# A change to a kernel

A Trainium2 kernel in raw Bass. Each change is traced through the code before it is run; then its result is given, and at the end why.

## The inputs

From the reference program:

~~~python
D_MODEL = 1024
BATCH = 1
SEQ = 1024
DEPTH = 1
CHUNK = 64
POOL_WIDTH = 1024
POOL_WINDOWS = (2, 4, 8, 16)
POOL_GROUPS = len(POOL_WINDOWS)
POOL_GROUP_WIDTH = POOL_WIDTH // POOL_GROUPS
HGRN_WIDTH = 1024
HGRN_EXPAND = 128
HGRN_HEADS = HGRN_WIDTH // HGRN_EXPAND
HGRN_HEAD_V = HGRN_WIDTH // HGRN_HEADS
MIX_WIDTH = POOL_WIDTH + HGRN_WIDTH
IN_WIDTH = 2 * POOL_WIDTH + 4 * HGRN_WIDTH
EPS = 1e-6
MIX_WIDTH_2 = D_MODEL
HEAD_DIM = 64
ATTN_WIDTH = MIX_WIDTH_2 // 2
ATTN_HEADS = ATTN_WIDTH // HEAD_DIM
SGU_WIDTH = MIX_WIDTH_2 - ATTN_WIDTH
SGU_GROUP_DIM = 64
SGU_GROUPS = SGU_WIDTH // SGU_GROUP_DIM
SGU_CHUNK = 128
DILATED_PATTERNS = ((128, 1), (512, 4), (2048, 16))
BLOCK_Q = 128
ROPE_THETA = 500000.0
ROT_DIM = HEAD_DIM // 4
ROT_HALF = ROT_DIM // 2
D_FF = ((8 * D_MODEL // 3 + 255) // 256) * 256
IN_PROJ_WIDTH = 3 * ATTN_WIDTH + 2 * SGU_WIDTH
RMS_EPS = 1e-6
LN_EPS = 1e-5
_drawn_inputs = setup_inputs
def setup_inputs(seed=0):
    out = dict(first_inputs(seed))
    for name, value in second_inputs(seed + 1).items():
        if name != "x":
            out[name + "_2"] = value
    return out
def setup_inputs(seed=0):
    import zlib
    import numpy as np
    out = dict(_drawn_inputs(seed))
    spreads = {}
    factors = {'ada_b': 3.178,
     'pool_scale': 12.975,
     'hgrn_norm_w': 10.055,
     'sgu_ln_gain_2': 6.401,
     'sgu_ln_bias_2': 35.819}
    for name, (base, spread) in spreads.items():
        noise = np.random.default_rng([zlib.crc32(name.encode()), seed]).standard_normal(out[name].shape)
        drawn = base * np.exp(spread * noise) if base else spread * noise
        out[name] = __import__('jax').numpy.asarray(drawn.astype(out[name].dtype))
    for name, factor in factors.items():
        out[name] = (out[name] * factor).astype(out[name].dtype)
    return out
~~~

## The kernel

This version passes the check below. Parts that the changes do not touch are left out, as marked.

~~~python
import math
from contextlib import ExitStack
import numpy as np
import concourse.bass as bass
import concourse.mybir as mybir
F32 = mybir.dt.float32
F32R = mybir.dt.float32r
I32 = mybir.dt.int32
ACT = mybir.ActivationFunctionType
ALU = mybir.AluOpType
AX = mybir.AxisListType
P = 128
D = 1024
S = 1024
KT = D // P
NT = S // P
HALF = 512
PAGE = 1024
HEADS = 8
SPANS = [64, 32, 16, 8, 4]
BASE = 4
NL = len(SPANS)
POOL_WINDOWS = (2, 4, 8, 16)
GROUPS = 4
# ... lines 25 to 34 left out
EPS = 1e-6
# ... lines 36 to 41 left out
NEG = -1e30
VEC = [("ada_b", 24), ("norm_pre_w", 8), ("pool_scale", 8), ("hgrn_lower_bounds", 8),
       ("hgrn_norm_w", 1), ("pre_mix_norm_2", 8), ("attn_out_norm_2", 4), ("sgu_out_norm_2", 4),
       ("pre_ffn_norm_2", 8), ("sgu_b_spatial_2", 8)]
VROW, VROWS = {}, 0
# ... lines 47 to 55 left out
RAW = 4
# ... lines 57 to 63 left out
BANK_OF = {name: b for b, name in enumerate(FIRST_PRODUCTS)}
# ... lines 65 to 88 left out
T_GROUPS = OJ // 2
# ... lines 90 to 92 left out
S0_BASE, SPAT_BASE, FREQ_BASE = 4 * T_GROUPS, 64 * T_GROUPS, 64 * T_GROUPS
# ... lines 94 to 114 left out
TASKS = 11
SPAN_TASK = [4, 5, 7, 8, 9]
SPAN_BANK = [6, 7, 6, 7, 6]
TASK_BASE, TASK_U, TASK_O, TASK_MS = 3, 6, 10, 11
C_U, C_G, C_Q, C_F, C_V, C_GH = 0, 8, 16, 24, 32, 40
IN2_BLOCKS = [0, 4, 1, 2, 3]
B_IQ, B_IK, B_IV, B_IU, B_IVS = [IN2_BLOCKS.index(_b) for _b in range(5)]
# ... lines 122 to 131 stand in the diff
def program(nc, ap):
    ctx = ExitStack()
    with ctx:
        def sb(name, shape, dt=F32):
            return ctx.enter_context(nc.sbuf_tensor(name, shape, dt))
        def sem(name):
            return ctx.enter_context(nc.semaphore(name))
        h_hi = sb("h_hi", [P, KT, S], F32R)
        h_hi_at = nc.sbuf_base - KT * S * 4
        h_lo = sb("h_lo", [P, KT, S], F32R)
        h_lo_at = nc.sbuf_base - KT * S * 4
        w_raw = sb("w_raw", [P, RAW, 1024])
        w_raw_at = nc.sbuf_base - RAW * 1024 * 4
        w_hi = sb("w_hi", [P, 2, 1024], F32R)
        w_hi_at = nc.sbuf_base - 2 * 1024 * 4
        w_lo = sb("w_lo", [P, 2, 1024], F32R)
        w_lo_at = nc.sbuf_base - 2 * 1024 * 4
        arena = sb("arena", [P, 27 * PAGE])
        arena_at = nc.sbuf_base - 27 * PAGE * 4
        ident = sb("ident", [P, P])
        ones = sb("ones", [P, P])
        cols = sb("cols", [P, VROWS])
        lvl_mask = sb("lvl_mask", [P, P + NL * 64], I32)
        st = sb("st", [P, 160])
        psum = ctx.enter_context(nc.psum_tensor("psum", [P, 8, HALF], F32))
        def rounded_pages(name, i, n):
            return nc.alloc_sbuf_tensor_at(name, [P, n * PAGE], F32R, offset=arena_at + i * PAGE * 4)
# ... lines 159 to 162 left out
        def page(i, n=1):
            return arena[:, i * PAGE:(i + n) * PAGE]
        def tiles(i, n=NT):
            return page(i, n).rearrange("p (t c) -> p t c", c=PAGE)
        def two_banks(slot):
            return psum[:, 2 * slot:2 * slot + 2, :].rearrange("p b n -> p (b n)")
        def half_bank(n, half):
            return 0 if n == 1 and half == 0 else 4
        def col(name, i=0, n=1):
            return cols[:, VROW[name] + i:VROW[name] + i + n]
        silu_c = st[:, 0:8]
        c_col = silu_c
        mod = st[:, 8:24]
        mul_a = st[:, 24:32]
        lb = st[:, 32:40]
        one_lb = st[:, 40:48]
        lb_tmp = st[:, 48:56]
        ss = st[:, 56:72]
        ms = st[:, 72:80]
        rstd = st[:, 80:88]
# ... lines 183 to 190 left out
        rstd_pair = [st[:, 152 + 4 * i:156 + 4 * i] for i in range(2)]
# ... lines 192 to 201 stand in the diff
        B_SIG, B_K, B_B, B_Q, B_QE, B_VT, B_V, B_KDT, B_KD, B_ATT = range(16, 26)
        B_SQ = 7
        B_S, B_D, B_K4, B_Q4 = 2, (3, 4, 5), 6, 1
        U_PAGES = [(16, 21), (17, 18)]
# ... lines 206 to 211 stand in the diff
        XR = tiles(0)
        XO = tiles(8)
# ... lines 214 to 217 left out
        spare_lo = nc.alloc_sbuf_tensor_at("spare_lo", [P, KT * S], F32, offset=h_lo_at).rearrange("p (k c) -> p k c", c=S)
# ... lines 219 to 228 left out
        for name, at in (("B22", w_hi_at), ("B21", w_lo_at)):
# ... lines 230 to 290 left out
        x_mid = [nc.dram_tensor(f"x_mid{i}", [NT, P, D], F32, kind="Internal").ap() for i in range(2)]
# ... lines 292 to 294 left out
        raw_in = [sem(f"raw_in{i}") for i in range(RAW)]
        w_rounded, w_ready, w_used = sem("w_rounded"), sem("w_ready"), sem("w_used")
# ... lines 297 to 310 stand in the diff
                                                    sem("lf_done"), sem("b_done"))
        eb_done, end_done, dk_done, ek_done, kdec_done, qe_done = (
            sem("eb_done"), sem("end_done"), sem("dk_done"), sem("ek_done"), sem("kdec_done"), sem("qe_done"))
        d_done, e_done, lvl_done, task_full = sem("d_done"), sem("e_done"), sem("lvl_done"), sem("task_full")
        d4_ref, d4_done, e4_done, kq4_done, base_done, att_zero = (
            sem("d4_ref"), sem("d4_done"), sem("e4_done"), sem("kq4_done"), sem("base_done"), sem("att_zero"))
# ... lines 317 to 319 left out
        pu_done, pgs_done, pg_done, win_step, pd_done, pm_full, pmix_done, pw_in, rc_in = (
            sem("pu_done"), sem("pgs_done"), sem("pg_done"), sem("win_step"), sem("pd_done"), sem("pm_full"),
            sem("pmix_done"), sem("pw_in"), sem("rc_in"))
# ... lines 323 to 325 left out
        in2_free, in2_full, lnrow_in, spat_in, bias_in, freq_in = (
# ... lines 327 to 339 left out
        silu_a_done, silu_b_done, act_a_done, act_b_done = (sem("silu_a_done"), sem("silu_b_done"), sem("act_a_done"),
# ... lines 341 to 357 stand in the diff
            q, turn = O_LANDED[name]
            s_, base = ob_in[q + (j // 4 if name != "B21" else 0)]
            return s_, base + (32 * turn if name != "B21" else 64)
# ... lines 361 to 363 left out
        w_in_fm, gate_fm, up_fm = fm(ap["w_in"]), fm(ap["w_gate_2"]), fm(ap["w_up_2"])
# ... lines 365 to 367 left out
        down_b = ap["w_down_2"][0].rearrange("(j e p) (n c) -> e n p j c", e=2, p=P, c=HALF)
# ... lines 369 to 379 stand in the diff
                src = ap[name]
                src = src[0] if len(src.shape) > 2 else src
                if name == "sgu_b_spatial_2":
# ... lines 383 to 407 stand in the diff
                    load(s, slot_fm(s), w_in_fm[h + (C_F, C_GH, C_V, C_Q)[s]])
# ... lines 409 to 412 left out
            def store_t(h):
                sp.wait_ge(tw_done, 4 * h + 4)
# ... lines 415 to 422 stand in the diff
                load_head(h)
                store_t(h - 2)
                load_t(h - 1)
            load_head(T_GROUPS + 1, range(1))
            store_t(T_GROUPS - 1)
# ... lines 428 to 437 stand in the diff
                sp.dma_start(ob[name][:, j:j + 2, :], src[:, j:j + 2, :]).then_inc(ob_in[q][0], 16)
            sp.wait_ge(w_used, U_OUT)
# ... lines 440 to 566 left out
        def _(pool):
            unit_scale = ones[:].rearrange("p (a n) -> p a n", a=1).to_broadcast([P, KT, P])
            def split(u, s, landed, after, by_act=0):
                c = s % 2
                raw = w_raw[:, s, :]
                pool.wait_ge(raw_in[s], landed)
                if after is not None:
# ... lines 574 to 585 stand in the diff
                else:
# ... lines 587 to 737 left out
        def _(pe):
# ... lines 739 to 746 left out
            def fm_half(c, out, half):
                for k in range(KT):
                    mm = fm_k(c, out[:, half * HALF:(half + 1) * HALF], k, half)
                return mm
# ... lines 751 to 775 left out
            def transpose_half(n, half, ks, src=None):
                for k in ks:
                    i = T_BASE[n] + KT * (1 - half) + k
                    if i - T_BASE[n] >= 4:
                        taken(i - 3)
                    for a in range(4):
                        t = 4 * half + a
                        mm = pe.transpose(psum[:, half_bank(n, half) + k % 4, a * P:(a + 1) * P], (Y if src is None else src)[:, t, k * P:(k + 1) * P], ident[:])
                    mm.then_inc(tr_full, 1)
            def fm_half_staged(n, half, c, out, src=None):
                first = T_BASE[n] + KT * (1 - half)
                o = out[:, half * HALF:(half + 1) * HALF]
                for k in range(KT):
                    if k < 4:
                        transpose_half(n, half, [k + 4], src)
                    taken(first + k + 1)
                    mm = fm_k(c, o, k, half)
# ... lines 793 to 810 stand in the diff
                fm_unit(j % 2, out).then_inc(w_used, 1)
            def blocks128(x, i):
                return x[:, i * P:(i + 1) * P]
            def task_t0(h):
                pe.wait_ge(vt_done, h + 1)
                if not (type(h) is int and h == 0):
# ... lines 817 to 867 left out
            def head(h, z):
# ... lines 869 to 886 left out
                z(3, 0)
# ... lines 888 to 914 stand in the diff
                if half:
                    mm.then_inc(w_used, 1)
            head(0, lambda j, half: z_half(1, j, half))
            with pe.Fori(2, HEADS) as it:
# ... lines 919 to 927 left out
            def pool_mix(g):
                pe.wait_ge(pd_done, 2 * g + 2)
                pe.wait_ge(pw_in, 32)
                gr = G_ORDER[g]
                pw = page(PW[gr // 2])[:, (gr % 2) * HALF:(gr % 2 + 1) * HALF].rearrange("p (c d) -> p c d", c=2)
                for dt in range(2):
                    if g:
# ... lines 935 to 940 stand in the diff
                                           page(U_PAGES[g % 2][c])[:, half * HALF:(half + 1) * HALF],
                                           start=(c == 0), stop=(c == 1))
                    mm.then_inc(pm_full, 1)
            def pool_half(j, half):
                if half == 0:
                    pool_slot(0, j)
                    pe.wait_ge(w_ready, U_POOL + j + 1)
                mm = fm_half(j % 2, two_banks(j % 2), half)
                if half:
                    mm.then_inc(w_used, 1)
            head(HEADS - 1, pool_half)
            for g in range(1, GROUPS):
                for j in range(4):
# ... lines 954 to 959 stand in the diff
# ... lines 960 to 962 left out
                pe.matmul(o, ah[:, at], bh, start=(j == 0), stop=False)
                pe.matmul(o, ah[:, at], bl, start=False, stop=False)
                return pe.matmul(o, al[:, at], bh, start=False, stop=(j == OJ - 1))
# ... lines 966 to 1232 left out
        def _(act):
# ... lines 1234 to 1240 stand in the diff
            def root(m):
                act.wait_ge(ms_done, m + 1)
                A(ms, ms, ACT.Sqrt).then_inc(sqrt_done, 1)
            def take_hi(n, mul=None, order=range(KT)):
                for a, k in enumerate(order):
                    act.wait_ge(tr_full, T_BASE[n] + a + 1)
                    src = two_banks(T_SLOTS[n][a % len(T_SLOTS[n])])
                    if mul is None:
                        copy(h_hi[:, k, :], src).then_inc(hi_done, 1)
                    else:
                        A(h_hi[:, k, :], src, ACT.Identity, scale=mul(k)).then_inc(hi_done, 1)
            def take_hi_half(n, half, mul):
                for k in range(KT):
# ... lines 1254 to 1281 stand in the diff
                A(page(B_D[j % 3]), page(B_D[j % 3]), ACT.Exp).then_inc(e_done, 1)
            def base_exp(h):
                act.wait_ge(d4_done, h + 1)
                A(page(B_K4), page(B_Q4), ACT.Exp, scale=-1.0).then_inc(e4_done, 1)
                A(page(B_Q4), page(B_Q4), ACT.Exp).then_inc(e4_done, 1)
            def front(it, z0):
                act.wait_ge(w_used, z0 + 1)
# ... lines 1289 to 1291 left out
            def gate_sig(it):
                act.wait_ge(w_used, 4 * it + 2)
# ... lines 1294 to 1297 left out
            def decays(it):
                act.wait_ge(b_done, it + 1)
# ... lines 1300 to 1313 stand in the diff
                span_exp(h, 1)
                if not (type(h) is int and h == 0):
                    o_squares(h - 1)
                act.wait_ge(b_done, h + 1)
                A(qe, bB, ACT.Exp).then_inc(eb_done, 1)
            def take_vk(h):
                act.wait_ge(task_full, TASKS * h + 1)
# ... lines 1321 to 1326 left out
            def o_norm(h):
                act.wait_ge(task_full, TASKS * h + TASK_MS)
                A(page(B_SQ), two_banks(2), ACT.Ln, scale=1.0 / P, bias=EPS).then_inc(ln_done, 1)
                act.wait_ge(ln_done, h + 1)
                A(page(B_SQ), page(B_SQ), ACT.Exp, scale=-0.5).then_inc(rs_done, 1)
            def mix_slot(it):
# ... lines 1333 to 1341 stand in the diff
                begin(h)
                front(it, 4 * it)
                if not (type(it) is int and it == 1):
# ... lines 1345 to 1712 left out
        def _(dve):
            TT, TS, STT = dve.tensor_tensor, dve.tensor_scalar, dve.scalar_tensor_tensor
# ... lines 1715 to 1720 left out
            def stats(m, src, width, eps):
                mean_square(src, width, eps)
                invert(m)
            def take_lo(n, mul=None, order=range(KT)):
                for a, k in enumerate(order):
# ... lines 1726 to 1730 left out
                    else:
                        STT(h_lo[:, k, :], src, mul(k), hi, ALU.mult, ALU.subtract).then_inc(lo_done, 1)
            def take_lo_half(n, half, mul):
                for k in range(KT):
                    dve.wait_ge(hi_done, T_BASE[n] + KT * (1 - half) + k + 1)
                    at = h_hi[:, k, half * HALF:(half + 1) * HALF].bitcast(F32)
                    STT(h_lo[:, k, half * HALF:(half + 1) * HALF], psum[:, half_bank(n, half) + k % 4, :], mul(k), at,
# ... lines 1738 to 1748 stand in the diff
                dve.wait_ge(lb_step, 3)
# ... lines 1750 to 1795 stand in the diff
                dve.wait_ge(gsig_done, it + 1)
                m = arena[:, bass.ds((MIX + 8 + it) * PAGE, PAGE)]
                TT(m, m, two_banks(1), ALU.mult).then_inc(g_done, 1)
            def gate_f(it):
                dve.wait_ge(sig_done, it + 1)
                dve.wait_ge(lb_step, 5)
# ... lines 1802 to 1905 left out
            def back_3(h):
                dve.wait_ge(rs_done, h + 1)
                t1 = page(B_SQ)
                STT(t1, two_banks(3), col("hgrn_norm_w"), t1, ALU.mult, ALU.mult).then_inc(o1_done, 1)
                dve.wait_ge(o1_done, h + 1)
                dve.wait_ge(g_done, h + 1)
                m = arena[:, bass.ds((MIX + 8 + h) * PAGE, PAGE)]
# ... lines 1913 to 1925 stand in the diff
                    decay_sums(it)
                spans(it - 1, lambda: gate_g(it), next_f)
                decayed_keys(it)
            for it in range(1, HEADS):
# ... lines 1930 to 1939 left out
            def window(g, c):
# ... lines 1941 to 1943 left out
                for a in range(G_ORDER[g] + 1):
                    dst = page((S_A, S_B)[a % 2])
# ... lines 1946 to 1953 left out
                STT(u[:, w:S], src[:, w:S], 1.0 / w, u[:, w:S], ALU.mult, ALU.subtract).then_inc(pd_done, 1)
                dve.wait_ge(pd_done, 2 * g + c + 1)
            def pool_out(g):
                for dt in range(2):
                    dve.wait_ge(pm_full, 2 * g + dt + 1)
# ... lines 1959 to 1964 stand in the diff
            window(0, 0)
# ... lines 1966 to 1968 left out
            for g in range(1, GROUPS):
                for c in range(2):
# ... lines 1971 to 1976 stand in the diff
                    name = ("B11", "B21")[k // 4]
                    dve.wait_ge(hi_done, T_BASE[4] + k + 1)
                    STT(x_lo[name][:, k % 4, :], psum[:, 4 + k % 4, :], mul(k), x_hi[name][:, k % 4, :].bitcast(F32),
                        ALU.mult, ALU.subtract).then_inc(lo_done, 1)
# ... lines 1981 to 2533 left out
    bias = np.where(n > 0, np.log(np.maximum(n, 1)), NEG).astype(np.float32)
# ... lines 2535 to 2562 left out
~~~

## The check

Each version is built for the chip and then run in the instruction-level simulator with its race detector on. The run must end, and the outputs must be finite and agree with the reference within bounds. A version can fail by a data race, a semaphore race, a deadlock, NaN or inf, wrong values, a read of memory that it has not written, or a refusal by the build. The simulator fills memory that was never written with NaN and refuses most reads of bytes that still belong to an earlier tile.

## Change 1, to the kernel above

~~~diff
--- before.py
+++ after.py
@@ -122,10 +122,15 @@
 N_SGU, N_SGU_SQ, N_SGU_NORM = 8, 17, 28
 T_ORDER = [4, 5, 6, 7, 0, 1, 2, 3]
 PAIRS = [T_ORDER[2 * _r:2 * _r + 2] for _r in range(NT // 2)]
-M_NORM, M_LN, M_SGU, M_ATT = 0, 7, 8, 9
-M_RES = [1, 10, 16]
+M_NORM, M_LN, M_SGU, M_ATT = (0, 1), 8, 9, 10
+M_RES = [2, 11, 17]
 T_BASE = [0, 2 * KT, 4 * KT, 5 * KT, 6 * KT]
 T_END = 8 * KT
+X_BANKS = 7
+CHUNK_BUFS = 4
+GATE_PARTS = 2 * KT + 2
+def x_turn(half, k):
+    return KT * (1 - half) + k
 T_SLOTS = {2: [2, 3, 1]}
 Q_ORDER = [4, 5, 6, 7, 0, 1, 2, 3]
 Q_SLOT = {4: 2, 5: 0, 6: 1, 7: 2, 0: 3, 1: 2, 2: 3, 3: 2}
@@ -192,10 +197,12 @@
         den_ = page(26)[:, 0:AH * NT]
         X0 = 0
         ADA = 8
-        ACC = 17
-        GATE_W = [9, 10, 11, 12, 13, 14, 15, 24]
-        JUNK0, JUNK1 = 20, 21
-        ADAB = 22
+        ACC = 26
+        GATE_W = 25
+        VECS, SQUARES = 20, 21
+        WHOLE = [20, 21]
+        FIRST_W = 22
+        FIRST_RAW = 18
         GATE_ROW = 26
         NPOST = 25
         MIX = 0
@@ -206,6 +213,13 @@
         S_A, S_B = 22, 24
         PW = [23, 19]
         RC = 20
+        chunk_w = lambda c: page(ADA + 2 * (c % CHUNK_BUFS), 2).rearrange("p (k c) -> p k c", c=2 * P)
+        chunk_acc = lambda c: page(ACC)[:, 2 * P * (c % 4):2 * P * (c % 4 + 1)]
+        first_ = rounded_pages("first_", FIRST_W, 4).rearrange("p (u e c) -> p u e c", e=2, c=PAGE)
+        first_hi, first_lo = [first_[:, :, e, :] for e in range(2)]
+        first_raw = page(FIRST_RAW, 2).rearrange("p (u c) -> p u c", c=PAGE)
+        gate_part = [page(GATE_W)[:, h * HALF:(h + 1) * HALF] for h in range(2)]
+        acc_mm = psum[:, X_BANKS, P:P + 2 * KT]
         gate_row = page(GATE_ROW)
         mixp = [page(MIX + i) for i in range(16)]
         Y = tiles(16)
@@ -297,14 +311,13 @@
         c_in, const_in, vec_in, pos_in, row_in = sem("c_in"), sem("const_in"), sem("vec_in"), sem("pos_in"), sem("row_in")
         x_in = [sem(f"x_in{t}") for t in range(NT)]
         ada_in = [sem(f"ada_in{i}") for i in range(4)]
-        gate_in, gate_acc = sem("gate_in"), sem("gate_acc")
-        ones_set, vec_t, cols_done = sem("ones_set"), sem("vec_t"), sem("cols_done")
-        silu_done, ada_acc, mod_mm, mod_done = sem("silu_done"), sem("ada_acc"), sem("mod_mm"), sem("mod_done")
-        lb_step, lb_exp = sem("lb_step"), sem("lb_exp")
+        gate_in, gate_acc = [sem(f"gate_in{h}") for h in range(2)], sem("gate_acc")
+        ones_set, silu_done, ada_acc, mod_mm, mod_done = (sem("ones_set"), sem("silu_done"), sem("ada_acc"),
+                                                          sem("mod_mm"), sem("mod_done"))
+        lb_step = sem("lb_step")
         ss_done, ms_done, sqrt_done, rstd_done = sem("ss_done"), sem("ms_done"), sem("sqrt_done"), sem("rstd_done")
-        xn_done, tr_full, hi_done, lo_tmp, lo_done = (sem("xn_done"), sem("tr_full"), sem("hi_done"),
-                                                      sem("lo_tmp"), sem("lo_done"))
-        whole_done = sem("whole_done")
+        xn_done, tr_full, hi_done, lo_done = sem("xn_done"), sem("tr_full"), sem("hi_done"), sem("lo_done")
+        xt_dve, xt_act, first_ready = sem("xt_dve"), sem("xt_act"), sem("first_ready")
         sig_done, gsig_done, g_done, vt_done, q_done = (sem("sig_done"), sem("gsig_done"), sem("g_done"),
                                                         sem("vt_done"), sem("q_done"))
         f_done, k_done, fc_done, lf_done, b_done = (sem("f_done"), sem("k_done"), sem("fc_done"),
@@ -341,17 +354,21 @@
                                                             sem("act_b_done"))
         odd_sent, even_sent, as_done = sem("odd_sent"), sem("even_sent"), sem("as_done")
         a_in, a_ready = [sem(f"a_in{j}") for j in range(4)], sem("a_ready")
-        b_in = [(s_, 32) for s_ in ada_in] + [(bias_in, 16), (freq_in, FREQ_BASE + 16)]
+        b_in = [(s_, 64) for s_ in ada_in] + [(bias_in, 16), (freq_in, FREQ_BASE + 16)]
         b22_taken, t_sum, t_rounded = sem("b22_taken"), sem("t_sum"), sem("t_rounded")
         x_ready = {"T1": sem("t1_ready"), "T2": sem("t2_ready"), "T3": sem("t3_ready"), "T4": sem("t4_ready"),
                    "B22": sem("b22_ready")}
         ln2_done = sem("ln2_done")
         o_step, o_hi, oa_lo, ob_lo, o_ssum, o_tsum, o_sums, o_p1 = (yb_full, sp_hi, sp_lo, v_done, kd_done, pg_done, pd_done, gsig_done)
         tw_in, tw_done, tw_sent = spat_in, s0_done, freq_in
-        ob_in = [(c_in, 16), (const_in, 32), (vec_in, 16 * len(VEC)), (gate_in, 16 * KT), (rc_in, 16), (pw_in, 32), (pos_in, 16)]
+        ob_in = [(c_in, 16), (const_in, 32), (vec_in, 16 * len(VEC)), (gate_in[0], 16 * (KT + 1)), (rc_in, 16), (pw_in, 32), (pos_in, 16)]
         qb_in = {"B11": (c_in, 112), "B12": (const_in, 128), "B22": (rc_in, 48), "B21": (vec_in, 16 * len(VEC) + 64)}
         def landed_q(name):
             return qb_in[name][0], qb_in[name][1] + 16
+        def xt_taken(i):
+            k = i % KT
+            by_dve = (k % 2 == 0) == (i < KT)
+            return (xt_dve if by_dve else xt_act), 4 * (i // KT) + k // 2 + 1
         def raw_ready(k):
             return (lo_done if k % 2 else hi_done), T_BASE[3] + (2 if k in (4, 5) else 4 if k in (6, 7) else 6 if k < 2 else 8)
         def landed_b(name, j):
@@ -369,11 +386,22 @@
         @block.sync
         def _(sp):
             ada_v = ap["ada_w"][0].rearrange("(k p) n -> k p n", p=P)
-            def load_ada(k):
-                sp.dma_start(page(ADA + 2 * (k % 4), 2), ada_v[k][:, 0:2 * D]).then_inc(ada_in[k % 4], 16)
+            ada_c = ap["ada_w"][0].rearrange("(k p) (a f c) -> a f p k c", p=P, a=3, c=P)
+            def load_chunk(c):
+                for a in range(2):
+                    sp.dma_start(chunk_w(c)[:, :, a * P:(a + 1) * P], ada_c[a][c]).then_inc(ada_in[c % 4], 16)
+            def load_x0(t):
+                sp.dma_start(tiles(X0)[:, t, :], ap["x"][0, t * P:(t + 1) * P, :]).then_inc(x_in[t], 16)
+            def slot_fm(s):
+                return w_raw[:, s, :].rearrange("p (k c) -> p k c", c=P)
+            def slot_tm(s):
+                return w_raw[:, s, :].rearrange("p (k c) -> p k c", c=HALF)
+            def load(s, dst, src):
+                sp.dma_start(dst, src).then_inc(raw_in[s], 16)
             sp.dma_start(c_col, ap["c"].rearrange("a (k p) -> p (a k)", p=P), allow_slow_non_contiguous=True).then_inc(c_in, 16)
-            for k in range(4):
-                load_ada(k)
+            load_x0(4)
+            load_x0(6)
+            load_chunk(0)
             sp.dma_start(ident[:], ap["k_ident"]).then_inc(const_in, 16)
             for name, n in VEC:
                 r = VROW[name]
@@ -383,25 +411,20 @@
                     flat = src
                 else:
                     flat = src.rearrange("a (r c) -> (a r) c", c=P)
-                sp.dma_start(arena[r:r + n, JUNK0 * PAGE:JUNK0 * PAGE + P], flat).then_inc(vec_in, 16)
+                sp.dma_start(arena[r:r + n, VECS * PAGE:VECS * PAGE + P], flat).then_inc(vec_in, 16)
+            load_x0(0)
+            load_x0(2)
+            for s, c in enumerate((C_F, C_GH, C_V, C_Q)):
+                load(s, first_raw[:, s, :].rearrange("p (k c) -> p k c", c=P) if s < 2 else slot_fm(s), w_in_fm[c])
+            for c in range(1, KT):
+                if c >= CHUNK_BUFS:
+                    sp.wait_ge(ada_acc, KT * (c - CHUNK_BUFS + 1))
+                load_chunk(c)
+            for s in range(2):
+                sp.wait_ge(first_ready, 1)
+                load(s, slot_fm(s), w_in_fm[1 + (C_F, C_GH)[s]])
             sp.dma_start(lvl_mask[:], ap["k_level_mask"]).then_inc(const_in, 16)
-            for k in range(4, KT):
-                sp.wait_ge(ada_acc, k - 3)
-                load_ada(k)
-            def slot_fm(s):
-                return w_raw[:, s, :].rearrange("p (k c) -> p k c", c=P)
-            def slot_tm(s):
-                return w_raw[:, s, :].rearrange("p (k c) -> p k c", c=HALF)
-            def load(s, dst, src):
-                sp.dma_start(dst, src).then_inc(raw_in[s], 16)
-            for s, c in enumerate((C_F, C_GH, C_V, C_Q)):
-                load(s, slot_fm(s), w_in_fm[c])
             sp.dma_start(pos.bitcast(I32), ap["positions_2"][0].rearrange("(t p) -> p t", p=P), allow_slow_non_contiguous=True).then_inc(pos_in, 16)
-            sp.dma_start(arena[0:1, ADAB * PAGE:(ADAB + 1) * PAGE], ap["ada_b"][0:1, 2 * D:3 * D]).then_inc(row_in, 16)
-            sp.dma_start(page(NPOST), ap["norm_post_w"][0].partition_broadcast(P)).then_inc(row_in, 16)
-            sp.wait_ge(ada_acc, KT)
-            for k in range(KT):
-                sp.dma_start(page(GATE_W[k]), ada_v[k][:, 2 * D:3 * D]).then_inc(gate_in, 16)
             def load_head(h, slots=range(4)):
                 for s in slots:
                     sp.wait_ge(w_ready, 4 * h + s - 3)
@@ -415,8 +438,8 @@
                 for name in T_NAMES:
                     sp.dma_start(out_t[name][:, bass.ds(2 * h, 2), :], t_page[name]).then_inc(tw_sent, 16)
                 sp.wait_ge(tw_sent, 64 * h + 64)
-            load_head(1)
-            sp.wait_ge(gate_acc, KT)
+            load_head(1, range(2, 4))
+            sp.wait_ge(ada_acc, KT * KT)
             sp.wait_ge(tr_full, 2 * KT)
             load_t(0)
             with sp.Fori(2, T_GROUPS + 1) as h:
@@ -428,10 +451,25 @@
             load_head(T_GROUPS + 1, range(1, 4))
             with sp.Fori(T_GROUPS + 2, HEADS) as h:
                 load_head(h)
+            def load_gate(m):
+                k, h = m // 2, m % 2
+                if m >= 2:
+                    sp.wait_ge(gate_acc, m - 1)
+                if k < KT:
+                    sp.dma_start(gate_part[h], ada_v[k][:, 2 * D + h * HALF:2 * D + (h + 1) * HALF]).then_inc(gate_in[h], 16)
+                elif k == KT:
+                    sp.dma_start(gate_part[h][0:1, :], ap["ada_b"][0:1, 2 * D + h * HALF:2 * D + (h + 1) * HALF]).then_inc(gate_in[h], 16)
+                else:
+                    sp.dma_start(gate_part[h], ap["norm_post_w"][0, h * HALF:(h + 1) * HALF].partition_broadcast(P)).then_inc(row_in, 16)
+            gate_loads = {(2, 2): range(0, 2), (2, 3): range(2, 7), (3, 1): range(7, 12), (3, 2): range(12, 16), (3, 3): range(16, 20)}
             for i, g in enumerate(G_ORDER):
                 for s in range(4):
                     sp.wait_ge(w_ready, U_POOL + 4 * i + s - 3)
                     load(s, slot_fm(s), w_in_fm[2 * g + s // 2 + (C_U, C_G)[s % 2]])
+                    if (i, s) == (2, 2):
+                        sp.wait_ge(task_full, TASKS * (HEADS - 1) + TASK_O)
+                    for m in gate_loads.get((i, s), ()):
+                        load_gate(m)
             def load_out(name, j):
                 q = O_LANDED[name][0] + (j // 4 if name != "B21" else 0)
                 src = out_t[name] if name[0] == "T" else out_w[int(name[1] == "1")][int(name[2] == "2")]
@@ -574,12 +612,20 @@
                     pool.wait_ge(*after)
                 pool.tensor_tensor(w_hi[:, c, :].rearrange("p (a n) -> p a n", n=P), raw.rearrange("p (a n) -> p a n", n=P),
                                    unit_scale, ALU.mult).then_inc(w_rounded, 1)
-                pool.wait_ge(w_rounded, u + (1 - by_act))
+                pool.wait_ge(w_rounded, u + (2 * KT - 3 - by_act))
                 pool.tensor_tensor(w_lo[:, c, :], raw, w_hi[:, c, :].bitcast(F32), ALU.subtract).then_inc(w_ready, 1)
+            TT = pool.tensor_tensor
+            for s in range(4):
+                pool.wait_ge(raw_in[s], 16)
+            for k in range(KT):
+                at = slice(k * P, (k + 1) * P)
+                pool.wait_ge(w_rounded, 2 * k + 1)
+                x = TT(w_lo[:, :, at], first_raw[:, :, at], w_hi[:, :, at].bitcast(F32), ALU.subtract)
+                x.then_inc(first_ready, 1) if k < KT - 1 else x.then_inc(w_ready, 2)
+                pool.wait_ge(w_rounded, 2 * k + 2)
+                x = TT(first_lo[:, :, at], w_raw[:, 2:4, at], first_hi[:, :, at].bitcast(F32), ALU.subtract)
+                x.then_inc(first_ready, 1) if k < KT - 1 else x.then_inc(w_ready, 2)
             pool.wait_ge(ones_set, 1)
-            for s in range(4):
-                split(s, s, 16, None if s < 2 else (w_used, s - 1))
-            TT = pool.tensor_tensor
             def t_sum_ahead(i, name):
                 if name == "T3":
                     pool.wait_ge(tw_in, 64 * i)
@@ -793,18 +839,41 @@
                 return mm
             def ready(u):
                 pe.wait_ge(w_ready, u + 1)
+            x0 = tiles(X0)
+            def x_transposes(half):
+                for k in range(KT):
+                    i = x_turn(half, k)
+                    if i >= X_BANKS:
+                        pe.wait_ge(*xt_taken(i - X_BANKS))
+                    for a in range(4):
+                        t = 4 * half + a
+                        mm = pe.transpose(psum[:, i % X_BANKS, a * P:(a + 1) * P], x0[:, t, k * P:(k + 1) * P], ident[:])
+                    mm.then_inc(tr_full, 1)
+            def chunk_sums(c):
+                pe.wait_ge(ada_acc, KT * (c + 1))
+                pe.wait_ge(mod_done, 2 * c if c else 1)
+                for a in range(2):
+                    mm = pe.matmul(acc_mm[:, 2 * c + a:2 * c + a + 1], chunk_acc(c)[:, a * P:(a + 1) * P], ones[:, 0:1], start=True, stop=True)
+                mm.then_inc(mod_mm, 1)
+            def first_weights(u):
+                return [x[:, u % 2, :] for x in ((w_hi, w_lo) if u < 2 else (first_hi, first_lo))]
+            def first_k(u, half, k):
+                wh, wl = [x[:, k * P:(k + 1) * P] for x in first_weights(u)]
+                xh, xl = [x[:, k, half * HALF:(half + 1) * HALF] for x in (h_hi, h_lo)]
+                o = psum[:, 2 * u + half, :]
+                pe.matmul(o, wh, xh, start=(k == 0), stop=False)
+                pe.matmul(o, wh, xl, start=False, stop=False)
+                return pe.matmul(o, wl, xh, start=False, stop=(k == KT - 1))
+            pe.wait_ge(const_in, 16)
+            pe.wait_ge(xn_done, 4)
+            x_transposes(1)
             pe.wait_ge(vec_in, 16 * len(VEC))
-            pe.wait_ge(const_in, 32)
-            pe.transpose(psum[:, 1, 0:VROWS], arena[0:VROWS, JUNK0 * PAGE:JUNK0 * PAGE + P], ident[0:VROWS, 0:VROWS]).then_inc(vec_t, 1)
-            x0 = tiles(X0)
+            pe.transpose(psum[:, X_BANKS, 0:VROWS], arena[0:VROWS, VECS * PAGE:VECS * PAGE + P], ident[0:VROWS, 0:VROWS]).then_inc(mod_mm, 1)
+            pe.wait_ge(ones_set, 1)
+            chunk_sums(0)
             pe.wait_ge(xn_done, NT)
-            transpose_half(0, 1, range(4), x0)
-            pe.wait_ge(ada_acc, KT)
-            pe.wait_ge(ones_set, 1)
-            acc = page(ACC, 2)
-            for f in range(16):
-                mm = pe.matmul(psum[:, 0, f:f + 1], acc[:, f * P:(f + 1) * P], ones[:, 0:1], start=True, stop=True)
-            mm.then_inc(mod_mm, 1)
+            x_transposes(0)
+            chunk_sums(1)
             V, KD, ATTN, SST = page(B_V), page(B_KD), page(B_ATT), page(B_S)
             def z_unit(u, j, out):
                 pe.wait_ge(w_ready, u + 1)
@@ -888,27 +957,37 @@
                 task_span(h, 3)
                 z(3, 1)
                 task_span(h, 4)
-            pe.wait_ge(mod_done, 1)
-            ready(0)
-            fm_half_staged(0, 1, 0, two_banks(0), x0)
-            transpose_half(0, 0, range(4), x0)
-            ready(1)
-            fm_half(1, two_banks(1), 1)
-            fm_half_staged(0, 0, 0, two_banks(0), x0).then_inc(w_used, 1)
-            fm_half(1, two_banks(1), 0).then_inc(w_used, 1)
-            pe.wait_ge(sig_done, 1)
-            z_unit(2, 2, two_banks(0))
-            pe.wait_ge(gate_acc, KT)
-            pe.wait_ge(row_in, 32)
-            for n in range(2):
-                pe.matmul(psum[:, 6 + n, :], ones[:], page(GATE_W[0])[:, n * HALF:(n + 1) * HALF], start=True, stop=False)
-                mm = pe.matmul(psum[:, 6 + n, :], ones[0:1, :], arena[0:1, ADAB * PAGE + n * HALF:ADAB * PAGE + (n + 1) * HALF],
-                               start=False, stop=True)
-            mm.then_inc(mod_mm, 1)
-            pe.wait_ge(g_done, 1)
-            z_unit(3, 3, two_banks(1))
+            for i in range(2 * KT - X_BANKS, 2 * KT):
+                pe.wait_ge(*xt_taken(i))
+            for k in range(KT):
+                if k + 2 < KT:
+                    chunk_sums(k + 2)
+                if k < KT - 1:
+                    pe.wait_ge(first_ready, 2 * k + 2)
+                else:
+                    ready(3)
+                pe.wait_ge(hi_done, 2 * k + 2)
+                pe.wait_ge(lo_done, 2 * k + 2)
+                for u in range(3):
+                    for half in range(2):
+                        mm = first_k(u, half, k)
+                    if k == KT - 1:
+                        mm.then_inc(w_used, 1)
+                first_k(3, 0, k)
+            pe.wait_ge(mod_done, 2 * KT + 1)
+            for k in range(KT):
+                mm = first_k(3, 1, k)
+            mm.then_inc(w_used, 1)
+            def gate_rows():
+                pe.wait_ge(gate_acc, GATE_PARTS)
+                pe.wait_ge(pmix_done, 4)
+                for n in range(2):
+                    mm = pe.matmul(psum[:, 6 + n, :], ones[:], page(ACC)[:, n * HALF:(n + 1) * HALF], start=True, stop=True)
+                mm.then_inc(mod_mm, 1)
             def z_half(it, j, half):
                 if half == 0:
+                    if type(it) is int and j == 1:
+                        pe.wait_ge(g_done, 1)
                     pe.wait_ge((vt_done, q_done, sig_done, g_done)[j], it + j // 2)
                     pe.wait_ge(w_ready, 4 * it + (j + 1))
                 mm = fm_half(j % 2, two_banks(j % 2), half)
@@ -935,6 +1014,8 @@
                         pe.wait_ge(pmix_done, 2 * g + dt - 1)
                     else:
                         pe.wait_ge(o1_done if dt == 0 else ln_done, HEADS)
+                    if g == GROUPS - 2 and dt == 1:
+                        pe.wait_ge(mod_done, 2 * KT + 2)
                     for half in range(2):
                         for c in range(2):
                             mm = pe.matmul(psum[:, 4 + 2 * dt + half, :], pw[:, c, dt * P:(dt + 1) * P],
@@ -954,6 +1035,8 @@
                     pool_unit(g, j)
                     if g == 1 and j < 2:
                         (task_o, task_ms)[j](HEADS - 1)
+                    if g == GROUPS - 1 and j == 2:
+                        gate_rows()
                 pool_mix(g - 1)
             def out_tile(n, j, t):
                 at = slice(t * P, (t + 1) * P)
@@ -1234,7 +1317,7 @@
             A = act.activation
             def copy(out, in_):
                 return A(out, in_, ACT.Copy)
-            for t in range(NT):
+            for t in (5, 7, 1, 3):
                 act.dma_start(tiles(X0)[:, t, :], ap["x"][0, t * P:(t + 1) * P, :]).then_inc(x_in[t], 16)
             act.wait_ge(c_in, 16)
             A(silu_c, c_col, ACT.Silu).then_inc(silu_done, 1)
@@ -1254,28 +1337,54 @@
                     act.wait_ge(tr_full, T_BASE[n] + KT * (1 - half) + k + 1)
                     A(h_hi[:, k, half * HALF:(half + 1) * HALF], psum[:, half_bank(n, half) + k % 4, :], ACT.Identity,
                       scale=mul(k)).then_inc(hi_done, 1)
-            for t in range(NT):
+            def x_square(i, t):
                 act.wait_ge(x_in[t], 16)
-                if t:
-                    act.wait_ge(ss_done, t)
-                A(page(JUNK1), tiles(X0)[:, t, :], ACT.Square, accum_out=ss[:, t:t + 1]).then_inc(ss_done, 1)
-            root(M_NORM)
-            act.wait_ge(rstd_done, 1)
-            for t in T_ORDER:
+                if i:
+                    act.wait_ge(ss_done, i)
+                A(page(SQUARES), tiles(X0)[:, t, :], ACT.Square, accum_out=ss[:, t:t + 1]).then_inc(ss_done, 1)
+            def x_root(half):
+                act.wait_ge(ms_done, M_NORM[1 - half] + 1)
+                q = ms[:, 4 * half:4 * half + 4]
+                A(q, q, ACT.Sqrt).then_inc(sqrt_done, 1)
+            def xt_copy(half, k):
+                i = x_turn(half, k)
+                act.wait_ge(tr_full, i + 1)
+                copy(spare_lo[:, k, half * HALF:(half + 1) * HALF], psum[:, i % X_BANKS, :]).then_inc(xt_act, 1)
+            def first_round(k):
+                at = slice(k * P, (k + 1) * P)
+                copy(w_hi[:, :, at], first_raw[:, :, at]).then_inc(w_rounded, 1)
+                copy(first_hi[:, :, at], w_raw[:, 2:4, at]).then_inc(w_rounded, 1)
+            for i, t in enumerate((4, 5, 6, 7)):
+                x_square(i, t)
+            x_root(1)
+            for i, t in enumerate((0, 1, 2, 3)):
+                x_square(4 + i, t)
+            x_root(0)
+            for k in (1, 3):
+                xt_copy(1, k)
+            act.wait_ge(rstd_done, 2)
+            for t in (2, 3):
                 A(tiles(X0)[:, t, :], tiles(X0)[:, t, :], ACT.Identity, scale=rstd[:, t:t + 1]).then_inc(xn_done, 1)
+            for k in (5, 7):
+                xt_copy(1, k)
+            for k in (0, 2, 4, 6):
+                xt_copy(0, k)
+            for s in range(4):
+                act.wait_ge(raw_in[s], 16)
+            first_round(0)
+            first_round(1)
+            for k in range(KT):
+                act.wait_ge(mod_done, 2 * k + 3)
+                for half in (1, 0):
+                    act.wait_ge(*xt_taken(x_turn(half, k)))
+                A(h_hi[:, k, :], spare_lo[:, k, :], ACT.Identity, scale=mul_a[:, k:k + 1], bias=mod[:, k:k + 1]).then_inc(hi_done, 1)
+                if k >= 2:
+                    act.wait_ge(lo_done, 2 * k - 2)
+                A(page(WHOLE[k % 2]), spare_lo[:, k, :], ACT.Identity, scale=mul_a[:, k:k + 1], bias=mod[:, k:k + 1]).then_inc(hi_done, 1)
+                if k + 2 < KT:
+                    first_round(k + 2)
             act.wait_ge(lb_step, 1)
-            A(lb_tmp, lb_tmp, ACT.Exp).then_inc(lb_exp, 1)
-            act.wait_ge(mod_done, 2)
-            for half in (1, 0):
-                for k in range(KT):
-                    i = KT * (1 - half) + k
-                    act.wait_ge(tr_full, i + 1)
-                    src = psum[:, half_bank(0, half) + k % 4, :]
-                    A(h_hi[:, k, half * HALF:(half + 1) * HALF], src, ACT.Identity, scale=mul_a[:, k:k + 1], bias=mod[:, k:k + 1]).then_inc(hi_done, 1)
-                    if k % 2:
-                        if i >= 2:
-                            act.wait_ge(lo_done, i - 1)
-                        A(page(JUNK0)[:, HALF:D], src, ACT.Identity, scale=mul_a[:, k:k + 1], bias=mod[:, k:k + 1]).then_inc(whole_done, 1)
+            A(lb_tmp, lb_tmp, ACT.Exp).then_inc(silu_done, 1)
             bB, qe, vt = page(B_B), page(B_QE), page(B_VT)
             def span_exp(h, j):
                 act.wait_ge(d_done, NL * h + j + 1)
@@ -1300,14 +1409,14 @@
                 A(end_decay, bB.rearrange("p (c t) -> p c t", t=P)[:, :, P - 1], ACT.Exp).then_inc(end_done, 1)
                 act.wait_ge(dk_done, it + 1)
                 A(page(B_KDT), page(B_KDT), ACT.Exp).then_inc(ek_done, 1)
-            def take_q(it, z0):
+            def take_q(it, z0, slot=1):
                 act.wait_ge(w_used, z0 + 4)
                 if not (type(it) is int and it == 0):
                     act.wait_ge(lvl_done, NL * it)
-                copy(page(B_Q), two_banks(1)).then_inc(q_done, 1)
-            def take_v(it, z0):
+                copy(page(B_Q), two_banks(slot)).then_inc(q_done, 1)
+            def take_v(it, z0, slot=0):
                 act.wait_ge(w_used, z0 + 3)
-                copy(vt, two_banks(0)).then_inc(vt_done, 1)
+                copy(vt, two_banks(slot)).then_inc(vt_done, 1)
             def begin(h):
                 base_exp(h)
                 span_exp(h, 0)
@@ -1333,9 +1442,9 @@
                 return arena[:, bass.ds((MIX + 8 + it) * PAGE, PAGE)]
             front(0, 0)
             gate_sig(0)
-            take_v(0, 0)
+            take_v(0, 0, 2)
             log_f(0)
-            take_q(0, 0)
+            take_q(0, 0, 3)
             decays(0)
             def step(it):
                 h = it - 1
@@ -1738,11 +1847,12 @@
                         ALU.mult, ALU.subtract).then_inc(lo_done, 1)
             dve.memset(ones[:], 1.0).then_inc(ones_set, 1)
             def small_vectors():
-                dve.wait_ge(vec_t, 1)
-                dve.tensor_copy(cols[:], psum[:, 1, 0:VROWS]).then_inc(cols_done, 1)
-                dve.wait_ge(cols_done, 1)
+                dve.wait_ge(mod_mm, 1)
+                dve.tensor_copy(cols[:], psum[:, X_BANKS, 0:VROWS]).then_inc(mod_done, 1)
+                dve.wait_ge(mod_done, 1)
+            def lower_bounds():
                 TT(lb_tmp, col("hgrn_lower_bounds", 0, 8), col("hgrn_lower_bounds", 0, 8), ALU.subtract).then_inc(lb_step, 1)
-                dve.wait_ge(lb_exp, 1)
+                dve.wait_ge(silu_done, 2)
                 dve.reciprocal(lb, lb_tmp).then_inc(lb_step, 1)
                 dve.wait_ge(lb_step, 2)
                 TT(lb_tmp, lb_tmp, lb, ALU.mult).then_inc(lb_step, 1)
@@ -1750,46 +1860,61 @@
                 TT(lb, lb_tmp, lb_tmp, ALU.subtract).then_inc(lb_step, 1)
                 dve.wait_ge(lb_step, 4)
                 TS(one_lb, lb, -1.0, 1.0, ALU.mult, ALU.add).then_inc(lb_step, 1)
+            def x_stats(half):
+                dve.wait_ge(ss_done, 4 * (2 - half))
+                TS(ms[:, 4 * half:4 * half + 4], ss[:, 4 * half:4 * half + 4], 1.0 / D, EPS, ALU.mult, ALU.add).then_inc(ms_done, 1)
+            def x_rstd(half):
+                dve.wait_ge(sqrt_done, M_NORM[1 - half] + 1)
+                dve.reciprocal(rstd[:, 4 * half:4 * half + 4], ms[:, 4 * half:4 * half + 4]).then_inc(rstd_done, 1)
+                dve.wait_ge(rstd_done, M_NORM[1 - half] + 1)
+            def x_scale(t):
+                TS(tiles(X0)[:, t, :], tiles(X0)[:, t, :], rstd[:, t:t + 1], None, ALU.mult).then_inc(xn_done, 1)
+            def xt_copy(half, k):
+                i = x_turn(half, k)
+                dve.wait_ge(tr_full, i + 1)
+                dve.tensor_copy(spare_lo[:, k, half * HALF:(half + 1) * HALF], psum[:, i % X_BANKS, :]).then_inc(xt_dve, 1)
+            def chunk_sum(c):
+                dve.wait_ge(ada_in[c % 4], 32 * (c // 4 + 1))
+                w, acc = chunk_w(c), chunk_acc(c)
+                TS(acc, w[:, 0, :], silu_c[:, 0:1], None, ALU.mult).then_inc(ada_acc, 1)
+                for k in range(1, KT):
+                    dve.wait_ge(ada_acc, KT * c + k)
+                    STT(acc, w[:, k, :], silu_c[:, k:k + 1], acc, ALU.mult, ALU.add).then_inc(ada_acc, 1)
+            def chunk_shift(c):
+                dve.wait_ge(mod_mm, c + 2)
+                by_chunk = lambda x: x.rearrange("p (a k) -> p k a", a=2)[:, c, :]
+                TT(by_chunk(mod), acc_mm[:, 2 * c:2 * c + 2], by_chunk(col("ada_b", 0, 16)), ALU.add).then_inc(mod_done, 1)
+                dve.wait_ge(mod_done, 2 * c + 2)
+                STT(mul_a[:, c:c + 1], mod[:, 8 + c:9 + c], 1.0, col("norm_pre_w", c), ALU.add, ALU.mult).then_inc(mod_done, 1)
+            def low_part(k):
+                dve.wait_ge(hi_done, 2 * k + 2)
+                TT(h_lo[:, k, :], page(WHOLE[k % 2]), h_hi[:, k, :].bitcast(F32), ALU.subtract).then_inc(lo_done, 2)
+            x_stats(1)
+            x_rstd(1)
+            for t in (4, 5, 6, 7):
+                x_scale(t)
             dve.wait_ge(silu_done, 1)
-            acc = page(ACC, 2)
-            x0 = tiles(X0)
+            chunk_sum(0)
+            x_stats(0)
+            for k in (0, 2):
+                xt_copy(1, k)
+            small_vectors()
+            x_rstd(0)
+            for t in (0, 1):
+                x_scale(t)
+            for k in (4, 6):
+                xt_copy(1, k)
+            chunk_shift(0)
+            chunk_sum(1)
+            for k in (1, 3, 5, 7):
+                xt_copy(0, k)
             for k in range(KT):
-                if k == 4:
-                    dve.wait_ge(ss_done, NT)
-                    stats(M_NORM, ss[:, 0:8], D, EPS)
-                dve.wait_ge(ada_in[k % 4], 16 * (k // 4 + 1))
-                w = page(ADA + 2 * (k % 4), 2)
-                if k == 0:
-                    TS(acc, w, silu_c[:, 0:1], None, ALU.mult).then_inc(ada_acc, 1)
-                else:
-                    dve.wait_ge(ada_acc, k)
-                    STT(acc, w, silu_c[:, k:k + 1], acc, ALU.mult, ALU.add).then_inc(ada_acc, 1)
-            small_vectors()
-            dve.wait_ge(mod_mm, 1)
-            TT(mod, psum[:, 0, 0:16], col("ada_b", 0, 16), ALU.add).then_inc(mod_done, 1)
-            dve.wait_ge(mod_done, 1)
-            STT(mul_a, mod[:, 8:16], 1.0, col("norm_pre_w", 0, 8), ALU.add, ALU.mult).then_inc(mod_done, 1)
-            dve.wait_ge(mod_done, 2)
-            for half in (1, 0):
-                for k in range(KT):
-                    i = KT * (1 - half) + k
-                    dve.wait_ge(hi_done, i + 1)
-                    if k % 2:
-                        dve.wait_ge(whole_done, i // 2 + 1)
-                        x = page(JUNK0)[:, HALF:D]
-                    else:
-                        if i:
-                            dve.wait_ge(lo_done, i - 1)
-                        x = page(JUNK0)[:, 0:HALF]
-                        TS(x, psum[:, half_bank(0, half) + k % 4, :], mul_a[:, k:k + 1], mod[:, k:k + 1], ALU.mult, ALU.add).then_inc(lo_tmp, 1)
-                        dve.wait_ge(lo_tmp, i // 2 + 1)
-                    TT(h_lo[:, k, half * HALF:(half + 1) * HALF], x, h_hi[:, k, half * HALF:(half + 1) * HALF].bitcast(F32), ALU.subtract).then_inc(lo_done, 1)
-            gate_sum = page(GATE_W[0])
-            dve.wait_ge(gate_in, 16 * KT)
-            TS(gate_sum, gate_sum, silu_c[:, 0:1], None, ALU.mult).then_inc(gate_acc, 1)
-            for k in range(1, KT):
-                dve.wait_ge(gate_acc, k)
-                STT(gate_sum, page(GATE_W[k]), silu_c[:, k:k + 1], gate_sum, ALU.mult, ALU.add).then_inc(gate_acc, 1)
+                if k + 2 < KT:
+                    chunk_sum(k + 2)
+                if k + 1 < KT:
+                    chunk_shift(k + 1)
+                low_part(k)
+            lower_bounds()
             sig, kk_, bb, qq, qe = page(B_SIG), page(B_K), page(B_B), page(B_Q), page(B_QE)
             b_chunks = bb.rearrange("p (c t) -> p c t", t=P)
             def gate_g(it):
@@ -1913,13 +2038,9 @@
                 TT(m, m, t1, ALU.mult).then_inc(o_done, 1)
             gate_f(0)
             gate_g(0)
-            dve.wait_ge(mod_mm, 2)
-            dve.wait_ge(row_in, 32)
-            TT(gate_row, two_banks(3), page(NPOST), ALU.mult).then_inc(mod_done, 1)
-            dve.wait_ge(mod_done, 3)
-            dve.memset(page(B_ATT), 0.0).then_inc(att_zero, 1)
             decay_sums(0)
             decayed_keys(0)
+            dve.memset(page(B_ATT), 0.0).then_inc(att_zero, 1)
             def step(it):
                 def next_f():
                     gate_f(it)
@@ -1959,6 +2080,23 @@
                     dve.wait_ge(pg_done, 2 * g + dt + 1)
                     m = mixp[2 * G_ORDER[g] + dt]
                     STT(m, two_banks(2 + dt), col("pool_scale", 2 * G_ORDER[g] + dt), m, ALU.mult, ALU.mult).then_inc(pmix_done, 1)
+            def gate_sum(m):
+                k, h = m // 2, m % 2
+                acc = page(ACC)[:, h * HALF:(h + 1) * HALF]
+                dve.wait_ge(gate_in[h], 16 * (k + 1))
+                if k:
+                    dve.wait_ge(gate_acc, m - 1)
+                if k == 0:
+                    TS(acc, gate_part[h], silu_c[:, 0:1], None, ALU.mult).then_inc(gate_acc, 1)
+                elif k < KT:
+                    STT(acc, gate_part[h], silu_c[:, k:k + 1], acc, ALU.mult, ALU.add).then_inc(gate_acc, 1)
+                else:
+                    TT(acc[0:1, :], acc[0:1, :], gate_part[h][0:1, :], ALU.add).then_inc(gate_acc, 1)
+            def gate_rows():
+                dve.wait_ge(mod_mm, KT + 2)
+                dve.wait_ge(row_in, 32)
+                TT(gate_row, two_banks(3), page(NPOST), ALU.mult).then_inc(mod_done, 1)
+            gate_sums = {(1, 1): range(0, 5), (2, 0): range(5, 10), (2, 1): range(10, 14), (3, 0): range(14, 18)}
             h = HEADS - 1
             spans(h, lambda: pool_gate(0, 0), lambda: pool_gate(0, 1))
             dve.wait_ge(task_full, TASKS * h + TASK_O)
@@ -1971,6 +2109,10 @@
                     window(g, c)
                     if g > 1 or c:
                         pool_gate(g, c)
+                    for m in gate_sums.get((g, c), ()):
+                        gate_sum(m)
+                if g == GROUPS - 1:
+                    gate_rows()
                 pool_out(g - 1)
             def take_b11(mul, ks):
                 for k in ks:
~~~

### Trace

1. The hunks in order.
   - Constants: `M_NORM` becomes a pair and the other M indices move up by 1. `X_BANKS`, `CHUNK_BUFS`, `GATE_PARTS` and `x_turn` are new.
   - Pages: `ACC` 26, `GATE_W` 25, `VECS`/`SQUARES` 20/21, `WHOLE` [20, 21], `FIRST_W` 22..25, `FIRST_RAW` 18..19, and `acc_mm` in bank 7.
   - Semaphores: `gate_in` splits, `xt_dve`, `xt_act` and `first_ready` arrive, and several are dropped. `ada_in` ends at 64.
   - SP: `ada_w` comes in chunks, `lvl_mask` loads later, and gate loads move into the pool phase.
   - Pool: units 0..3 are split per k slice, and the `w_rounded` offset changes.
   - PE: x transposes, `chunk_sums`, `first_k`, late `gate_rows`.
   - ACT and DVE: matching copies, scales, sums and shifts. Q and V come from slots 3 and 2, and the `B_ATT` memset moves.

2. RMS counts. `x_stats(1)` waits `ss_done` 4 and gives `ms_done` 1; `x_root(1)` waits `M_NORM[0] + 1` = 1. Half 0 uses 8 and 2. There are two root turns instead of one, so `M_RES = [2, 11, 17]` and 8, 9, 10 are the old values plus 1.

3. Can `xn_done` 4 be met by ACT's scales of tiles 2 and 3? ACT waits `rstd_done` 2. DVE reaches `x_rstd(0)` only after `small_vectors`, which waits `mod_mm` 1, and PE issues that transpose after its own `wait_ge(xn_done, 4)`. The increments are ordered behind the wait.

4. Transpose banks. Turn i uses bank i % 7. Turn 7 waits turn 0 (DVE, count 1); turn 8 waits turn 1 (ACT, 1); turn 11 waits turn 4 (DVE, 3); turn 15 waits turn 8 (ACT, 5). DVE copies even k of half 1 and odd k of half 0, which is what `by_dve` says. Before the products PE waits turns 9..15, so banks 0..6 are clear.

5. Bank 7. The transposed vectors use columns 0..80 (`VROWS` = 81) and `acc_mm` uses 128..143. `small_vectors` gives `mod_done` 1; shift c gives 2c+2 after its PSUM read and 2c+3 after `mul_a`. `chunk_sums(c)` waits 2c, the PSUM read of shift c-1; c = 0 waits 1, c = 7 waits 14. `first_k(3, 1, k)` waits 17, the end of shift 7. The PSUM page of the Trainium skill says two engines on one bank and quadrant collide, and these waits keep them apart. Each sum is a single start/stop matmul in its own column, so clearing has-written bits loses nothing.

6. Chunk buffers. Chunk 4 is loaded after `ada_acc` 8 and chunk 7 after 32. DVE waits 32 then 64 on `ada_in[c % 4]`, the full count of two DMAs each time, and the later pair cannot start before the first wait has passed. `chunk_acc(4)` reuses slot 0 in trip k = 2, after shift 2 has seen `mod_mm` 4, while PE read slot 0 by `mod_mm` 2.

7. Does the PE/DVE loop close on itself? At trip k PE's `chunk_sums(k+2)` needs `ada_acc` 8(k+3) and the read in shift k+1; DVE's shift k+1 needs `mod_mm` k+3, issued one trip earlier. ACT at k needs `mod_done` 2k+3, and `low_part(k)` then needs `hi_done` 2k+2. All point backwards. `WHOLE[k % 2]` is rewritten after `lo_done` 2k-2, which `low_part(k-2)` supplies. h_lo shares bytes with `spare_lo[:, k, :]`, but `hi_done` 2k+2 follows both ACT reads.

8. First weights. ACT makes 16 `w_rounded` increments. For unit 4, Pool's own increment makes 17, and the wait is 4 + 13 = 17. `first_ready` reaches 14, matching PE's 2k+2 at k = 6; the last slice gives `w_ready` 4 for `ready(3)`. The load of `w_raw` slots 0 and 1 waits `first_ready` 1, by which point Pool and ACT have both passed `raw_in[s]` 16. Pages 18/19 are free once `w_ready` is 4, before any `w_used`.

9. Are pages 22..25 overwritten while PE reads them? `log_f(0)` follows `take_v`'s `w_used` 3 on ACT, covering unit 2 on 22/23. `decays(0)` follows `take_q`'s `w_used` 4, and the KDT `Exp` in it raises `ek_done`. The `B_ATT` memset on 25 now sits behind `decayed_keys(0)`, whose body is left out; its key product needs that `Exp`. Z slot 1 has the new `g_done` 1 wait and slot 0 has `vt_done` 1, which follows the sigma read on ACT's strict FIFO. `task_t0` waits `vt_done` before reusing the V banks.

10. Gate loads. Load m waits `gate_acc` m-1, the sum that freed the same half. At (2,3), loads 2..6 need sums 0..4, all in DVE's (1,1). At (3,1), 7..11 need 5..9 in (2,0). At (3,2), 12..15 need 10..13 in (2,1). At (3,3), 16..19 need 14..17 in (3,0), which depends on units already loaded. No cycle remains. Page 25 is first loaded after `task_full` 87, where `task_o(7)` has finished reading ATT.

11. Gate product. PE waits `gate_acc` 18 and `pmix_done` 4, so banks 6/7 have been read for group 1. `mod_mm` becomes 1 + 8 + 1 = 10 = `KT + 2`; DVE's write gives `mod_done` 18, which `pool_mix(2)` awaits before dt = 1. Writing `gate_row` over `ACC` on page 26 follows PE's read. Bias is added into row 0 only, so summing over partitions gives it once.

12. `const_in`. PE now waits 16 where it waited 32. Can `lvl_mask`'s increments meet that wait? Its DMA follows SP's wait on `first_ready`, hence ACT's `first_round`, hence `tr_full`, hence PE's wait. That closes. But removing the 32 also removes a path by which mask readers were ordered behind the load. No printed line before them waits for 32, and the mask's readers are among the lines left out, so whether they wait themselves cannot be read here.

13. `lo_done` and `w_ready` rise by 2 from one compute instruction. The Trainium skill's overview gives 1 for compute semaphores, a convention whose enforcement is not printed. Totals are unchanged: `hi_done`, `lo_done` and `tr_full` end at 16, `w_ready` and `w_used` at 4.

14. The printed protocol closes in every place tried. The riskiest new access is the first-weight area under pages 22..25, closed by `take_q`'s `w_used` wait ahead of `decays(0)`. The remaining doubt is a data race on `lvl_mask`, if its unseen readers relied on PE's old wait. The forecast is a pass, with that reservation.

Verdict before the run: it passes the check (chance of passing: 64 in 100).

### Result

The version passed the check. It also gave the right result on a Trainium2 chip.

## Why change 1 passed

A near version failed with a semaphore race:

~~~text
SemaphoreRace: DVE (I-10384) waits for semaphore $120 ada_in0 >= 32, which can be met by SP (I-76) (incremented it to 16), SP (I-77) (incremented it to 32) and also by SP (I-101) (incremented it to 48), SP (I-102) (incremented it to 64): on hardware the wait may pass after either.
~~~

From that version to this one (the hunks that bear on the fault; 8 others are left out):

~~~diff
--- before.py
+++ after.py
@@ -128,5 +128,5 @@
 T_END = 8 * KT
 X_BANKS = 7
-CHUNK_BUFS = 5
+CHUNK_BUFS = 4
 GATE_PARTS = 2 * KT + 2
 def x_turn(half, k):
~~~

The easiest break is two weight chunks sharing one semaphore. `load_chunk` raises `ada_in[c % 4]`, so chunks 0 and 4 both use `ada_in[0]`, and DVE takes chunk 0 at `32 * (c // 4 + 1)` = 32. Chunk 4's increments must be ordered after that wait, or after the increments that it counts.

`if c >= CHUNK_BUFS:` with `CHUNK_BUFS = 4` makes SP wait `ada_acc` 8 first. All eight sums of chunk 0 come after DVE's wait. The same holds for chunks 5, 6 and 7, which wait 16, 24 and 32.

The near version had `CHUNK_BUFS = 5`. There `4 >= 5` is false and chunk 4 was loaded ungated. The message shows the result: I-76 and I-77 bring `ada_in0` to 16 and 32, and I-101 and I-102, likely chunk 4's two DMAs, to 48 and 64, and the wait for 32 can be met by either pair.

The rule is in the message, and the Trainium skill's DMA page gives the hardware reason: two DMAs in flight on one semaphore can fill each other's count before the first has landed. The near version's other differing lines are not named in the message; their separate effect is not run.

The trace in hindsight. The forecast was right. Step 6 decided it: chunk 4 "is loaded after `ada_acc` 8", and "the later pair cannot start before the first wait has passed", which is exactly what the near version lacked. Step 14 named another access, the weights under pages 22..25, as riskiest; that is a ranking that no printed run tests.

Step 9 rested on the left-out bodies of `log_f` and `decayed_keys`, and step 12 on left-out readers of `lvl_mask`. The pass settles both doubts for the simulator, as well as step 13's about increments of 2. The right result on the chip agrees but proves no ordering there.

To carry over. When a change alters how many DMA buffers are in flight, compare that depth with the number of semaphores they rotate over. If the depth is larger, check that a later load's increments on the same semaphore are ordered after the earlier wait, or after the increments which that wait counts.
